# Two-layer transformer trunk with gated feed-forwards and two attention kinds

A Trainium2 kernel in Tile, and a series of changes to it. Each change is traced through the code, then its result is given.

The kernel runs six stages over 256 tokens held as two 128-row tiles in `self.x`: feed-forward, even attention, feed-forward, feed-forward, odd attention, feed-forward, with a final norm at the end. Weights arrive through `nc.sync` into `raw` tiles, and `supply` and `low` split each piece into a high part on the scalar engine and a low part on the vector engine, so that `mm` can issue three matmuls per product into a PSUM bank. Norms, rotary embedding, softmax and transposes are written as generators, which `tick` steps between matmuls according to their wait counts. Constants live in `mats` and in tiles filled by the `tables` generator during the first stage. Tile slots and tracked accesses order the engines, and PE, Activation, DVE and SP run in the order of the code.

## The inputs

The reference program's inputs, by name, type and shape:

~~~text
x: float32 [1, 256, 1024]
ffn1_norm: float32 [2, 1024]
ffn1_w_gate: float32 [2, 1024, 2816]
ffn1_w_up: float32 [2, 1024, 2816]
ffn1_w_down: float32 [2, 2816, 1024]
mix_norm: float32 [2, 1024]
ffn2_norm: float32 [2, 1024]
ffn2_w_gate: float32 [2, 1024, 2816]
ffn2_w_up: float32 [2, 1024, 2816]
ffn2_w_down: float32 [2, 2816, 1024]
even_w_in: float32 [1, 1024, 1536]
a_q_norm: float32 [1, 64]
a_k_norm: float32 [1, 64]
b_sink: float32 [1, 8]
even_w_out: float32 [1, 1024, 1024]
odd_w_qkv: float32 [1, 1024, 3072]
c_rel_bias: float32 [1, 16, 15, 31]
odd_w_out: float32 [1, 1024, 1024]
final_norm: float32 [1024]
~~~

## The kernel

This version passes the check below.

~~~python
from contextlib import ExitStack
import numpy as np
import concourse.bass as bass
import concourse.tile as tile
from concourse import mybir
F32 = mybir.dt.float32
F32R = mybir.dt.float32r
BF16 = mybir.dt.bfloat16
AF = mybir.ActivationFunctionType
ALU = mybir.AluOpType
AX = mybir.AxisListType
PSUM = bass.MemoryType.PSUM
P = 128
T = 256
NT = 2
D = 1024
KD = D // P
FF = 2816
HD = 64
GRID_W = 64
ROWS = T // GRID_W
EPS = 1e-6
THETA = 10000.0
NEG = -1e30
SCALE = HD ** -0.5
FF_CHUNKS = [512, 512, 512, 512, 384, 384]
PIECES = 15
AHEAD = 14
RATE = 0.53
EVEN_RATE = 0.48
ODD_RATE = 0.51
HELD = 4
X_WAIT = 5
R_WAIT = 3
GLU_WAIT = 5
NAT_WAIT = 2
ROPE_WAIT = 3
KB_WAIT = 6
KA_WAITS = [2, 5]
QA_WAIT = 9
EVEN_GAP = {'a': 2, 'b': 2}
ODD_GAP = [4, 3]
EVEN_WAITS = {'a': [[2, 3, 4, 0], [0, 3, 3, 1, 1, 0]], 'b': [[2, 3, 2, 0], [0, 3, 2, 0, 0, 1]]}
ODD_WAITS = [[[2, 4, 5, 4], [2, 4, 5, 3, 1, 2]], [[0, 4, 4, 4], [4, 3, 3, 5, 0, 2]]]
WARM = 4
FILL = 1
SQ_WAIT = [4, 8]
AHEAD_START = 8
FIRST = [1, 1, 2, 2, 2]
HALF = [slice(0, HD), slice(HD, P)]
BANKS = {"pj": 2, "s": 3, "o": 1, "tp": 2}
ORDERED = {
    mybir.EngineType.PE, mybir.EngineType.Activation, mybir.EngineType.DVE, mybir.EngineType.SP
}
class Piece:
    def __init__(self, raw, uses, first):
        self.raw, self.uses, self.first, self.parts = raw, uses, first, None
def constants():
    f = np.float32
    def angles(pos, dim):
        inv = f(THETA) ** (-np.arange(0, dim, 2, dtype=f) / f(dim))
        a = pos.astype(f)[:, None] * inv[None, :]
        return np.cos(a), np.sin(a)
    pos = np.arange(T)
    c1, s1 = angles(pos, HD)
    cr, sr = angles(pos // GRID_W, HD // 2)
    cc, sc = angles(pos % GRID_W, HD // 2)
    ax_c = np.concatenate([cr, cr, cc, cc], 1)
    ax_s = np.concatenate([-sr, sr, -sc, sc], 1)
    ro_c = np.concatenate([c1, c1], 1)
    ro_s = np.concatenate([-s1, s1], 1)
    tab = np.stack([ax_c, ax_s, ro_c, ro_s, ro_c * f(SCALE), ro_s * f(SCALE)], 1)
    tab = tab.reshape(NT, P, 6, HD).transpose(1, 0, 2, 3).reshape(P, NT * 6 * HD)
    ident = np.eye(P, dtype=f)
    q = np.arange(P)[:, None]
    k = np.arange(P)[None, :]
    far0 = np.where(k <= q, f(0), f(NEG))
    far1 = np.where(k >= q, f(0), f(NEG))
    col = np.arange(GRID_W)
    start = np.clip(col - 8, 0, GRID_W - 16)
    inside = (col[None, :] >= start[:, None]) & (col[None, :] < start[:, None] + 16)
    near = np.where(inside, f(0), f(NEG))
    near = np.concatenate([near, near], 0)[:, ::-1]
    mats = np.concatenate([ident, far0, far1, near], 1)
    return {
        "c_tab": np.ascontiguousarray(tab.astype(f)),
        "c_mats": np.ascontiguousarray(mats.astype(f)),
    }
class Stage:
    def __init__(self, n):
        self.n, self.hT, self.r = n, [[], []], [None, None]
class Trunk:
    def __init__(self, ctx, tc, a, out):
        self.ctx, self.tc, self.nc, self.a, self.out = ctx, tc, tc.nc, a, out
        pool = lambda name, bufs, **kw: ctx.enter_context(tc.tile_pool(name=name, bufs=bufs, **kw))
        self.one = pool("one", 1)
        self.two = pool("two", 2)
        self.ph = None
        self.raw = pool("raw", 3)
        self.wp = pool("wp", PIECES)
        self.acc = pool("acc", 1, space=PSUM)
        self.n = 0
        self.rate = RATE
        self.tasks, self.last, self.last_v = [], [], [EPS] * NT
        self.units, self.whole, self.queue, self.live, self.due, self.half = self.plan(), [], [], 0, 0, None
    def name(self, s):
        self.n += 1
        return f"{s}_{self.n}"
    def bank(self, tag):
        return self.acc.tile([P, 512], F32, tag=tag, name=self.name(tag), bufs=BANKS[tag])
    def t(self, shape, tag, bufs=1, dtype=F32):
        return self.ph.tile(shape, dtype, tag=tag, name=self.name(tag), bufs=bufs)
    def phase(self, body, *args):
        with self.tc.tile_pool(name=self.name("phase"), bufs=1, reuse_waits="tile") as self.ph:
            body(*args)
    def spawn(self, gen, wait=0):
        task = [wait, gen]
        self.tasks.append(task)
        return task
    def start(self, gen):
        task = self.spawn(gen)
        self.step(task)
        return task
    def step(self, task):
        try:
            task[0] = next(task[1])
        except StopIteration:
            self.tasks.remove(task)
            task[1] = None
    def finish(self, task):
        while task[1] is not None:
            self.tick(False)
    def tick(self, supply=True):
        self.low()
        for task in list(self.tasks):
            task[0] -= 1
            if task[0] <= 0 and task[1] is not None:
                self.step(task)
        if supply:
            self.due += self.rate
            if self.due >= 1 and self.live < AHEAD:
                self.due = min(self.due - 1, 1)
                self.supply()
    def plan(self):
        a = self.a
        def columns(w2d, spans, units=None):
            w = sum(n for _, n in spans)
            k = 0
            for nk in units or (4, 4):
                pieces, o = [], 0
                for c0, n in spans:
                    src = w2d[k * P : (k + nk) * P, c0 : c0 + n].rearrange("(k p) n -> p k n", p=P)
                    pieces.append(((slice(0, P), slice(0, nk), slice(o, o + n)), src))
                    o += n
                yield pieces, nk, w, [2]
                k += nk
        def ffn(n, l, stage):
            c0 = 0
            for w in FF_CHUNKS:
                first = FIRST if stage == 0 and c0 == 0 else None
                yield from columns(a[n + "_w_gate"][l], [(c0, w)], first)
                yield from columns(a[n + "_w_up"][l], [(c0, w)])
                c0 += w
            for f in range(0, FF // P, 2):
                src = a[n + "_w_down"][l][f * P : (f + 2) * P, :].rearrange("(k p) n -> p k n", p=P)
                yield [(slice(0, P), src)], 2, D, [2, 3 if stage == 5 else 2]
        def even():
            w_in, w_out = a["even_w_in"][0], a["even_w_out"][0]
            for spans in ([(512, 256), (1280, 256)], [(768, 512)], [(0, 512)]):
                yield from columns(w_in, spans)
            for g in (1, 0):
                for nh in range(2):
                    pieces = []
                    for s in range(2):
                        r0 = g * 512 + s * 256
                        src = w_out[r0 : r0 + 256, nh * 512 : nh * 512 + 512].rearrange("(j p) n -> p j n", p=HD)
                        pieces.append((slice(64 * s, 64 * s + 64), src))
                    yield pieces, 4, 512, [2]
        def odd():
            w_qkv, w_out = a["odd_w_qkv"][0], a["odd_w_out"][0]
            for g in range(2):
                for i in (1, 0, 2):
                    yield from columns(w_qkv, [(i * D + g * 512, 512)])
            for g in range(2):
                for nh in range(2):
                    src = w_out[g * 512 : g * 512 + 512, nh * 512 : nh * 512 + 512].rearrange("(j p) n -> p j n", p=P)
                    yield [(slice(0, P), src)], 4, 512, [2]
        yield from ffn("ffn1", 0, 0)
        yield from even()
        yield from ffn("ffn2", 0, 2)
        yield from ffn("ffn1", 1, 3)
        yield from odd()
        yield from ffn("ffn2", 1, 5)
    def load(self):
        unit = next(self.units, None)
        if unit is None:
            return
        pieces, nk, w, uses = unit
        if nk * w > 512:
            raw = self.raw.tile([P, nk, w], F32, tag="raw", name=self.name("raw"))
        else:
            raw = self.t([P, nk, w], "raw", 2)
        for sl, src in pieces:
            self.nc.sync.dma_start(raw[sl], src)
        new = [
            Piece(raw[:, k, c : min(c + 512, w)], uses[c // 512], k + c == 0) for k in range(nk) for c in range(0, w, 512)
        ]
        self.whole += new
        self.queue += new
    def supply(self):
        self.low()
        if not self.whole:
            return
        piece = self.whole.pop(0)
        if piece.first:
            self.load()
        w = piece.raw.shape[-1]
        hi = self.wp.tile([P, w], F32R, tag="hi", name=self.name("hi"))
        lo = self.wp.tile([P, w], F32R, tag="lo", name=self.name("lo"))
        self.high_part(hi, piece.raw)
        piece.parts = (hi, lo)
        self.half = piece
        self.live += 1
    def low(self):
        if self.half is not None:
            self.low_part(self.half.parts[1], self.half.raw, self.half.parts[0])
            self.half = None
    def take(self, n):
        while len(self.queue) < n:
            self.load()
        got, self.queue = self.queue[:n], self.queue[n:]
        return got
    def mm(self, ps, lh, piece, first, last, sl=slice(None)):
        while piece.parts is None:
            self.supply()
        if piece is self.half:
            self.low()
        (h, l), (wh, wl) = lh, (t[:, sl] for t in piece.parts)
        mm = self.nc.tensor.matmul
        mm(ps, h, wh, start=first, stop=False)
        mm(ps, h, wl, start=False, stop=False)
        mm(ps, l, wh, start=False, stop=last)
        piece.uses -= 1
        self.live -= piece.uses == 0
        self.tick()
    def high_part(self, hi, src):
        self.nc.scalar.activation(hi, src, AF.Copy)
    def low_part(self, lo, src, hi):
        self.nc.vector.tensor_tensor(lo, src, hi.bitcast(F32), op=ALU.subtract)
    def rstd(self, ss, n, width):
        nc = self.nc
        v = self.two.tile([P, 16], F32, tag="var", name=self.name("var"))
        nc.vector.tensor_scalar(v[:, :n], ss, 1.0 / width, EPS, op0=ALU.mult, op1=ALU.add)
        r = self.two.tile([P, 16], F32, tag=f"rstd{n}", name=self.name("rstd"), bufs=4)
        nc.gpsimd.tensor_tensor(r[:, :n], v[:, :n], self.mhalf[:, :n], op=ALU.pow)
        return r
    def row_rstd(self, tt, dest):
        nc = self.nc
        ss = self.two.tile([P, 2], F32, tag="ss", name=self.name("ss"))
        for i in range(2):
            sq = self.one.tile([P, 512], F32, tag="sq", name=self.name("sq"))
            nc.scalar.activation(sq, self.x[tt][:, i * 512 : i * 512 + 512], AF.Square, accum_out=ss[:, i : i + 1])
            yield 1
        s = self.two.tile([P, 1], F32, tag="s1", name=self.name("s1"))
        nc.vector.tensor_tensor(s, ss[:, 0:1], ss[:, 1:2], op=ALU.add)
        dest[tt] = self.rstd(s, 1, D)[:, 0:1]
    def part_h(self, tb, tt, i, k, j):
        hi = self.one.tile([P, P], F32R, tag=f"hT{tt}{k}h", name=self.name("th"))
        lo = self.one.tile([P, P], F32R, tag=f"hT{tt}{k}l", name=self.name("tl"))
        gain = self.gains[:, i * KD + k : i * KD + k + 1]
        self.nc.scalar.activation(hi, tb[:, j * P : j * P + P], AF.Copy, scale=gain)
        return hi, lo
    def part_l(self, tb, tt, i, k, j, hl):
        gain = self.gains[:, i * KD + k : i * KD + k + 1]
        self.nc.vector.scalar_tensor_tensor(
            hl[1], tb[:, j * P : j * P + P], gain, hl[0].bitcast(F32), op0=ALU.mult, op1=ALU.subtract
        )
    def prepare(self, tt, i, half, dest):
        nc = self.nc
        tb = self.bank("tp")
        for j in range(4):
            b = half * 4 + j
            nc.tensor.transpose(tb[:, j * P : (j + 1) * P], self.x[tt][:, b * P : (b + 1) * P], self.ident)
        yield 1
        his = [self.part_h(tb, tt, i, half * 4 + j, j) for j in range(4)]
        yield 1
        for j, hl in enumerate(his):
            self.part_l(tb, tt, i, half * 4 + j, j, hl)
        dest += his
    def ready(self, tt):
        while len(self.now.hT[tt]) < KD:
            self.tick(False)
        return self.now.hT[tt]
    def rstd_of(self, tt):
        while self.now.r[tt] is None:
            self.tick(False)
        return self.now.r[tt]
    def split_T(self, src, n, tag, dest):
        tb = self.turned(src, n)
        yield 1
        yield from self.split_psum(tb, n, tag, dest)
    def turned(self, src, n=4):
        tb = self.bank("tp")
        for i in range(n):
            self.nc.tensor.transpose(tb[:, i * P : (i + 1) * P], src[:, i * P : (i + 1) * P], self.ident)
        return tb
    def split_psum(self, tb, n, tag, dest):
        hi = self.t([P, n, P], f"{tag}h", 1, F32R)
        lo = self.t([P, n, P], f"{tag}l", 1, F32R)
        flat = lambda t: t.rearrange("p a b -> p (a b)")
        self.high_part(flat(hi), tb[:, : n * P])
        yield 1
        self.low_part(flat(lo), tb[:, : n * P], flat(hi))
        dest += [(hi[:, i, :], lo[:, i, :]) for i in range(n)]
    def stack_q(self, tb, tag, bufs, dest):
        X = [self.t([P, 4 * P], f"{tag}{s}", bufs, F32R) for s in range(2)]
        for s in range(2):
            self.high_part(X[s][HALF[s]], tb[HALF[s]])
        yield 1
        for s in range(2):
            self.low_part(X[s][HALF[1 - s]], tb[HALF[s]], X[s][HALF[s]])
        dest += [[X[s][:, b * P : b * P + P] for s in range(2)] for b in range(4)]
    def stack_k(self, tb, Z, X):
        for s in range(2):
            self.high_part(Z[s][HALF[s]], tb[HALF[s]])
        yield 1
        for s in range(2):
            self.nc.gpsimd.tensor_copy(X[s][HALF[1 - s]], Z[s][HALF[s]].bitcast(F32))
            self.low_part(X[s][HALF[s]], tb[HALF[s]], Z[s][HALF[s]])
    def keys_tiles(self, shape, name, bufs=1):
        Z, X = ([self.t(shape, f"{name}{kind}{s}", bufs, F32R) for s in range(2)] for kind in "zx")
        for s in range(2):
            self.nc.gpsimd.memset(Z[s][HALF[1 - s]].bitcast(F32), 0.0)
        return Z, X
    def project(self, hT, pieces, tag):
        ps = self.bank(tag)
        n = len(pieces)
        for k in range(n):
            self.mm(ps[:, : pieces[k].raw.shape[-1]], hT[k], pieces[k], k == 0, k == n - 1)
        return ps
    def add_to_x(self, tt, sl, ps, scale, last=True):
        nxt = self.next
        if nxt.n < 6:
            yield 1
        self.nc.vector.scalar_tensor_tensor(
            self.x[tt][:, sl], ps, scale, self.x[tt][:, sl], op0=ALU.mult, op1=ALU.add
        )
        if last:
            self.after(tt, sl, nxt)
    def first_gates(self, W):
        nc, now = self.nc, self.now
        ps = [self.bank("s") for _ in range(NT)]
        turned = []
        def turn(j):
            banks = [self.bank("pj" if j % 2 else "tp") for _ in range(NT)]
            for tt in range(NT):
                for i in range(2):
                    k = 2 * j + i
                    nc.tensor.transpose(banks[tt][:, i * P : i * P + P], self.x[tt][:, k * P : k * P + P], self.ident)
            return banks
        def parts(j, banks):
            for tt in range(NT):
                now.hT[tt] += [self.part_h(banks[tt], tt, 0, 2 * j + i, i) for i in range(2)]
            for i in range(2):
                self.supply()
                for tt in range(NT):
                    self.part_l(banks[tt], tt, 0, 2 * j + i, i, now.hT[tt][2 * j + i])
                self.low()
        parts(0, turn(0))
        for _ in range(FILL):
            self.warm()
        self.due = -AHEAD_START * RATE
        for tt in range(NT):
            self.spawn(self.row_rstd(tt, now.r), SQ_WAIT[tt])
        for j in range(KD // 2):
            if j + 1 < KD // 2:
                banks = turn(j + 1)
                parts(j + 1, banks)
            for k in (2 * j, 2 * j + 1):
                for tt in range(NT):
                    self.mm(ps[tt], now.hT[tt][k], W[k], k == 0, k == KD - 1)
        return ps
    def ffn(self):
        nc = self.nc
        self.rate = RATE
        gT = [[], []]
        tasks = [[], []]
        def silu(tt, w, g, s):
            yield 1
            nc.scalar.activation(s[:, :w], g[:, :w], AF.Silu, scale=self.rstd_of(tt))
        def glu(tt, ci, w, u, s):
            yield 1
            m = self.t([P, 512], "glu", 2)
            nc.vector.scalar_tensor_tensor(m[:, :w], u[:, :w], self.now.r[tt], s[:, :w], op0=ALU.mult, op1=ALU.mult)
            yield GLU_WAIT
            yield from self.split_T(m, w // P, f"g{tt}_{ci}_", gT[tt])
        for ci, w in enumerate(FF_CHUNKS):
            G = self.take(KD)
            S = []
            if self.now.n + ci == 0:
                both = self.first_gates(G)
            for tt in range(NT):
                g = both[tt] if self.now.n + ci == 0 else self.project(self.ready(tt), G, "s")
                S.append(self.t([P, 512], "silu", 2))
                self.start(silu(tt, w, g, S[tt]))
            U = self.take(KD)
            for tt in range(NT):
                u = self.project(self.now.hT[tt], U, "pj")
                tasks[tt].append(self.start(glu(tt, ci, w, u, S[tt])))
        nf = FF // P
        W = {}
        parts = [[slice(0, 512), slice(512, 1024)] for _ in range(NT)]
        if self.next.n == 6:
            self.last_gain = self.t([P, D], "last_gain")
            self.last = [self.t([P, D], f"last{tt}") for tt in range(NT)]
            self.nc.sync.dma_start(self.last_gain, self.a["final_norm"].partition_broadcast(P))
            parts[1] = [slice(0, 512), slice(512, 768), slice(768, 1024)]
        Y = [[self.bank(("o", "pj")[i] if tt == 0 else "s") for i in range(len(parts[tt]))] for tt in range(NT)]
        def use(f, tt, i):
            while len(gT[tt]) <= f:
                self.tick(False)
            sl = parts[tt][i]
            ps = Y[tt][i][:, : sl.stop - sl.start]
            at = slice(sl.start % 512, (sl.stop - 1) % 512 + 1)
            self.mm(ps, gT[tt][f], W[f][sl.start // 512], f == 0, f == nf - 1, at)
            return ps
        for f in range(nf - HELD):
            W[f] = self.take(2)
            for tt in range(NT):
                for i in range(len(parts[tt])):
                    use(f, tt, i)
        for f in range(nf - HELD, nf):
            W[f] = self.take(2)
        for tt in range(NT):
            for i, sl in enumerate(parts[tt]):
                for f in range(nf - HELD, nf):
                    ps = use(f, tt, i)
                self.start(self.add_to_x(tt, sl, ps, 0.5))
    def attend(self, qT, has_q, kT, v, has_v, tag, dest, gap, waits, norm, sink=None, bias=None, scale=None):
        nc = self.nc
        pT, sums, exs = {}, {}, {}
        def pair(tt, b0, s):
            wait = iter(waits[s])
            if s == 0:
                sums[tt, b0] = self.t([P, 2, 2], "sums", 4)
                exs[tt, b0] = None if sink is None else self.t([P, 2, 2], "es", 4)
            e = exs[tt, b0]
            S = self.scores(tt, b0, s, qT(tt), kT, sink is not None)
            yield next(wait)
            src, m, by = self.maxima(S, tt, b0, s, sink, bias, scale)
            if e is not None:
                nc.gpsimd.tensor_tensor(e[:, s, :], sink[:, s * 4 + b0 : s * 4 + b0 + 2], m, op=ALU.add)
            yield next(wait)
            p = self.exps(src, m, by, sums[tt, b0][:, s, :])
            if e is not None:
                nc.scalar.activation(e[:, s, :], e[:, s, :], AF.Exp)
            self.normalise(p, sums[tt, b0][:, s, :], None if e is None else e[:, s, :], norm)
            yield next(wait)
            tb = self.transposed(p)
            yield next(wait)
            pT[tt, b0, s] = self.t([P, 2, 2, P], "pt", 4)
            flat = pT[tt, b0, s].rearrange("p a b c -> p (a b c)")
            nc.scalar.activation(flat, tb, AF.Copy)
            if s == 0:
                return
            yield next(wait)
            O = self.bank("o")[:, : 2 * P]
            while not has_v():
                yield 1
            self.weigh(O, b0, v, pT[tt, b0, 0], pT[tt, b0, 1])
            yield next(wait)
            yield from self.split_psum(O, 2, f"{tag}{tt}{b0}", dest[tt])
        for tt in range(NT):
            for b0 in (0, 2):
                for s in range(2):
                    while not has_q(tt):
                        yield 1
                    self.start(pair(tt, b0, s))
                    yield gap
        while len(dest[NT - 1]) < 4:
            yield 1
    def weigh(self, O, b0, v, *pT):
        for i in range(2):
            for kc in range(2):
                for s in range(2):
                    self.nc.tensor.matmul(
                        O[64 * s : 64 * s + 64, i * P : i * P + P],
                        v(b0 + i, s, kc),
                        pT[s][:, i, kc, :],
                        start=(kc == 0),
                        stop=(kc == 1),
                    )
    def scores(self, tt, b0, s, qT, kT, masked):
        nc = self.nc
        S = self.bank("s").rearrange("p (h k) -> p h k", h=2)
        for i in range(2):
            q, (kz, kx) = qT[b0 + i][s], kT(b0 + i)
            nc.tensor.matmul(S[:, i, :], q, kz[s], start=True, stop=False)
            nc.tensor.matmul(S[:, i, :], q, kx[s], start=False, stop=not masked)
            if masked:
                far = 1 - tt
                nc.tensor.matmul(S[:, i, far * P : far * P + P], self.ident16, self.far[tt], start=False, stop=True)
        return S
    def maxima(self, S, tt, b0, s, sink, bias, scale):
        nc = self.nc
        m = self.t([P, 2], "m", 6)
        src, by = S, [1.0, 1.0]
        if bias is None:
            nc.vector.tensor_reduce(m, S, axis=AX.X, op=ALU.max, negate=True)
        else:
            grid = lambda t: t.rearrange("p (m k) -> p m k", k=GRID_W)
            src = self.t([P, 2, T], "p", 4)
            for i in range(2):
                nc.vector.tensor_tensor_reduce(
                    grid(src[:, i, :]), grid(S[:, i, :]), bias(tt, b0 + i, s), 1.0, NEG, ALU.add, ALU.max, m[:, i : i + 1]
                )
            mm = m
            m = self.t([P, 2], "m2", 6)
            nc.vector.tensor_scalar(m, mm, -1.0, None, op0=ALU.mult)
        if scale is not None:
            by = scale(tt, b0, s)
            mm = m
            m = self.t([P, 2], "m2", 6)
            nc.vector.tensor_tensor(m, mm, by, op=ALU.mult)
            by = [by[:, i : i + 1] for i in range(2)]
        if sink is not None:
            sk = sink[:, s * 4 + b0 : s * 4 + b0 + 2]
            mm = m
            m = self.t([P, 2], "m2", 6)
            nc.vector.scalar_tensor_tensor(m, sk, -1.0, mm, op0=ALU.mult, op1=ALU.min)
        return src, m, by
    def exps(self, src, m, by, sums):
        nc = self.nc
        p = self.t([P, 2, T], "p", 4) if src.space == PSUM else src
        for i in range(2):
            nc.scalar.activation(
                p[:, i, :], src[:, i, :], AF.Exp, bias=m[:, i : i + 1], scale=by[i], accum_out=sums[:, i : i + 1]
            )
        return p
    def normalise(self, p, sums, e, eng):
        nc = self.nc
        if e is not None:
            tot = self.t([P, 2], "tot", 6)
            nc.vector.tensor_tensor(tot, sums, e, op=ALU.add)
            sums = tot
        r = self.t([P, 2], "r", 6)
        nc.vector.reciprocal(r, sums)
        for i in range(2):
            eng.tensor_scalar(p[:, i, :], p[:, i, :], r[:, i : i + 1], 1.0, op0=ALU.mult, op1=ALU.mult)
    def transposed(self, p):
        nc = self.nc
        tb = self.bank("tp")
        for i in range(2):
            for kc in range(2):
                o = (i * 2 + kc) * P
                nc.tensor.transpose(tb[:, o : o + P], p[:, i, kc * P : kc * P + P], self.ident)
        return tb
    def rope(self, eng, dst, x, heads, axial, C, S, r=None):
        b = lambda t: t.unsqueeze(1).to_broadcast([P, heads, HD])
        t1 = self.t([P, heads, HD], f"t1_{heads}", 2)
        t2 = self.t([P, heads, HD], f"t2_{heads}", 2)
        def times(o, i, t):
            if r is None:
                eng.tensor_tensor(o, i, t, op=ALU.mult)
            else:
                eng.scalar_tensor_tensor(o, i, r, t, op0=ALU.mult, op1=ALU.mult)
        times(t1, x, b(C))
        for ax in range(axial):
            w = HD // axial
            for half in range(2):
                o = slice(ax * w + half * w // 2, ax * w + (half + 1) * w // 2)
                i = slice(ax * w + (1 - half) * w // 2, ax * w + (2 - half) * w // 2)
                times(t2[:, :, o], x[:, :, i], b(S)[:, :, o])
        if heads == 8:
            view = lambda t: t.rearrange("p (s j) d -> p s j d", s=2)
            for s in range(2):
                eng.tensor_tensor(dst[:, :, s, :], view(t1)[:, s], view(t2)[:, s], op=ALU.add)
        else:
            eng.tensor_tensor(dst, t1, t2, op=ALU.add)
    def squares(self, x, n, r):
        sq = self.t([P, n, HD], f"sq{n}", 2)
        flat = lambda t: t.rearrange("p a b -> p (a b)")
        self.nc.scalar.activation(flat(sq), flat(x), AF.Square, scale=r)
        return sq
    def head_rstd(self, sq, n):
        ss = self.t([P, n], f"ssq{n}", 2)
        self.nc.vector.tensor_reduce(ss, sq, axis=AX.X, op=ALU.add)
        return self.rstd(ss, n, HD)[:, :n]
    def even(self, sink):
        nc = self.nc
        self.rate = EVEN_RATE
        flat = lambda t: t.rearrange("p a b -> p (a b)")
        tab = {
            "a": [[self.gtab[:, tt, i, :] for i in range(4)] for tt in range(NT)],
            "b": [[self.tab[:, tt, i, :] for i in (4, 5, 2, 3)] for tt in range(NT)],
        }
        axial = {"a": 2, "b": 1}
        kT = {g: self.keys_tiles([P, T], f"kT{g}") for g in "ab"}
        vv = {g: [self.t([P, P], f"v{g}{tt}") for tt in range(NT)] for g in "ab"}
        qT = {g: [[], []] for g in "ab"}
        oT = {g: [[], []] for g in "ab"}
        by = [None, None]
        made = {"a": [], "b": []}
        def keys(g, tt, ps):
            yield 1
            r = self.rstd_of(tt)
            o = 256 if g == "b" else 0
            k = self.t([P, 2, HD], f"k{g}", 2)
            kr = self.t([P, 2, HD], f"kr{g}", 2)
            nc.scalar.activation(flat(k), ps[:, o : o + P], AF.Copy, scale=r)
            nc.scalar.activation(vv[g][tt], ps[:, o + P : o + 2 * P], AF.Copy, scale=r)
            if g == "a":
                sq = self.squares(k, 2, 1.0)
                yield KA_WAITS[0]
                n = self.head_rstd(sq, 2)
                nc.gpsimd.tensor_tensor(k, k, n.unsqueeze(2).to_broadcast([P, 2, HD]), op=ALU.mult)
                yield KA_WAITS[1]
            self.rope(nc.gpsimd, kr, k, 2, axial[g], *tab[g][tt][2:])
            yield KB_WAIT
            tb = self.bank("tp")
            nc.tensor.transpose(tb[:, :P], flat(kr), self.ident)
            yield 1
            at = slice(tt * P, tt * P + P)
            yield from self.stack_k(tb[:, :P], *([t[:, at] for t in tiles] for tiles in kT[g]))
        def queries(g, tt, ps):
            yield 1
            r = self.now.r[tt]
            x = ps.rearrange("p (a b) -> p a b", a=8)
            qr = self.t([P, 4, 2, HD], "qr", 2)
            if g == "a":
                sq = self.squares(x, 8, r)
                self.rope(nc.vector, qr, x, 8, axial[g], *tab[g][tt][:2])
                yield QA_WAIT
                n = self.head_rstd(sq, 8)
                by[tt] = self.t([P, 8], f"by{tt}")
                nc.gpsimd.tensor_scalar(by[tt], n, r, 1.0, op0=ALU.mult, op1=ALU.mult)
            else:
                self.rope(nc.vector, qr, x, 8, axial[g], *tab[g][tt][:2], r)
                yield ROPE_WAIT
            tb = self.turned(qr.rearrange("p j s d -> p (j s d)"))
            yield 1
            yield from self.stack_q(tb, f"qT{g}{tt}", 1, qT[g][tt])
        def heads(g):
            return self.attend(
                lambda tt: qT[g][tt],
                lambda tt: len(made[g]) > 2 + tt and all(task[1] is None for task in made[g][: 3 + tt]),
                lambda b: kT[g],
                lambda b, s, kc: vv[g][kc][:, s * HD : s * HD + HD],
                lambda: True,
                f"oT{g}",
                oT[g],
                EVEN_GAP[g],
                EVEN_WAITS[g],
                nc.gpsimd,
                sink=sink if g == "b" else None,
                scale=(lambda tt, b, s: by[tt][:, s * 4 + b : s * 4 + b + 2]) if g == "a" else None,
            )
        def both():
            yield from heads("b")
            yield from heads("a")
        W = self.take(KD)
        for tt in range(NT):
            ps = self.project(self.ready(tt), W, "s")
            for g in "ba":
                made[g].append(self.start(keys(g, tt, ps)))
        attention = None
        for g in "ba":
            W = self.take(KD)
            for tt in range(NT):
                ps = self.project(self.now.hT[tt], W, "pj")
                made[g].append(self.start(queries(g, tt, ps)))
                if attention is None:
                    attention = self.start(both())
        self.out_proj([oT["b"], oT["a"]], attention)
    def out_proj(self, oT, attention):
        for g in range(2):
            W = self.take(8)
            for tt in range(NT):
                ps = [self.bank("pj") for _ in range(2)]
                for half in range(2):
                    while len(oT[g][tt]) < 2 * half + 2:
                        self.tick(False)
                    for nh in range(2):
                        for k in (2 * half, 2 * half + 1):
                            self.mm(ps[nh], oT[g][tt][k], W[nh * 4 + k], k == 0, k == 3)
                        if half == 1:
                            sl = slice(nh * 512, nh * 512 + 512)
                            self.start(self.add_to_x(tt, sl, ps[nh], 1.0, g == 1))
        self.finish(attention)
    def bias_table(self, rel, h0):
        nc = self.nc
        bias = self.t([P, 4, 6, GRID_W], "bias", 3)
        for h in range(4):
            for j in range(2):
                off = (h0 + h) * 465 + (5 - j) * 31 - 48
                src = bass.AP(rel.tensor, rel.offset + off, [[1, 64], [31, 6], [1, 64]])
                nc.sync.dma_start(bias[64 * j : 64 * j + 64, h, :, :], src)
        flat = bias.rearrange("p h m k -> p (h m) k")
        nc.gpsimd.tensor_tensor(flat, flat, self.near.unsqueeze(1).to_broadcast([P, 24, GRID_W]), op=ALU.add)
        return bias
    def odd(self, rel):
        nc = self.nc
        self.rate = ODD_RATE
        oT, made, groups = [[[], []], [[], []]], [[], []], []
        rs = [None, None]
        def natural(i, tt, ps, dst):
            yield 1
            r = self.rstd_of(tt)
            if i == 0 and rs[tt] is None:
                rs[tt] = self.t([P, 1], f"rs{tt}")
                nc.vector.tensor_scalar(rs[tt], r, SCALE, None, op0=ALU.mult)
            nat = self.t([P, 512], "nat", 2)
            nc.scalar.activation(nat, ps, AF.Copy, scale=rs[tt] if i == 0 else r)
            yield NAT_WAIT
            tb = self.turned(nat)
            yield 1
            if i == 0:
                yield from self.stack_q(tb, "oqT", 3, dst)
                return
            at = slice(tt * P, tt * P + P)
            tb = tb.rearrange("p (b t) -> p b t", b=4)
            yield from self.stack_k(tb, *([t[:, :, at] for t in tiles] for tiles in dst))
        def values(tt, ps, vv):
            yield 1
            v = self.t([P, 512], f"ov{tt}", 2)
            nc.scalar.activation(v, ps, AF.Copy, scale=self.now.r[tt])
            vv.append(v)
        def heads(g, qT, kT, vv, bias):
            return self.attend(
                lambda tt: qT[tt],
                lambda tt: len(made[g]) > 2 + tt and all(task[1] is None for task in made[g][: 3 + tt]),
                lambda b: [[t[:, b, :] for t in tiles] for tiles in kT],
                lambda b, s, kc: vv[kc][:, (2 * b + s) * HD : (2 * b + s + 1) * HD],
                lambda: len(vv) == NT,
                f"ot{g}_",
                oT[g],
                ODD_GAP[g],
                ODD_WAITS[g],
                nc.vector,
                bias=lambda tt, b, s: bias[b // 2][:, 2 * (b % 2) + s, 2 - 2 * tt : 6 - 2 * tt, ::-1],
            )
        def both():
            yield from groups[0]
            while len(groups) == 1:
                yield 1
            yield from groups[1]
        for g in range(2):
            bias = [self.bias_table(rel, g * 8 + 4 * i) for i in range(2)]
            qT = [[], []]
            kT = self.keys_tiles([P, 4, T], "okT", 2)
            vv = []
            for i in (1, 0, 2):
                W = self.take(KD)
                for tt in range(NT):
                    ps = self.project(self.ready(tt), W, "pj")
                    if i == 2:
                        self.start(values(tt, ps, vv))
                        continue
                    dst = qT[tt] if i == 0 else kT
                    made[g].append(self.start(natural(i, tt, ps, dst)))
                if i == 0:
                    groups.append(heads(g, qT, kT, vv, bias))
                    if g == 0:
                        attention = self.start(both())
        self.out_proj(oT, attention)
    def after(self, tt, sl, nxt):
        nc = self.nc
        if nxt.n < 6:
            half = sl.start // 512
            self.spawn(self.prepare(tt, nxt.n, half, nxt.hT[tt]), X_WAIT)
            if half == 1:
                self.spawn(self.row_rstd(tt, nxt.r), R_WAIT)
            return
        x, w, done = self.x[tt][:, sl], sl.stop - sl.start, sl.stop == D
        sq = self.t([P, 512], "sq", 2)
        v = self.two.tile([P, 1], F32, tag="last_v", name=self.name("v"), bufs=4)
        nc.vector.tensor_tensor_reduce(sq[:, :w], x, x, 1.0 / D, self.last_v[tt], ALU.mult, ALU.add, v)
        self.last_v[tt] = v
        if done:
            r = self.two.tile([P, 1], F32, tag="last_r", name=self.name("r"))
            nc.gpsimd.tensor_tensor(r, v, self.mhalf[:, 0:1], op=ALU.pow)
        y = self.last[tt][:, sl]
        (nc.vector if done else nc.gpsimd).tensor_tensor(y, x, self.last_gain[:, sl], op=ALU.mult)
        if not done:
            return
        out = self.out.rearrange("b s d -> (b s) d")[tt * P : tt * P + P, :]
        for n in range(4):
            y = self.last[tt][:, n * 256 : n * 256 + 256]
            if n == 1:
                nc.scalar.activation(y, y, AF.Copy, scale=r)
            else:
                nc.vector.tensor_scalar(y, y, r, None, op0=ALU.mult)
        for queue, half in ((nc.sync, slice(0, 512)), (nc.scalar, slice(512, D))):
            queue.dma_start(out[:, half], self.last[tt][:, half])
    def next_stage(self):
        self.now, self.next = self.next, Stage(self.next.n + 1)
    def tables(self):
        nc = self.nc
        yield 30
        nc.sync.dma_start(self.mats[:, P:], self.a["c_mats"][:, P:])
        self.tab = self.even_pool.tile([P, NT, 6, HD], F32, tag="tab", name="tab")
        nc.sync.dma_start(self.tab, self.a["c_tab"].rearrange("p (t i d) -> p t i d", t=NT, i=6))
        m16 = self.even_pool.tile([P, 3 * P], BF16, tag="m16", name="m16")
        nc.gpsimd.tensor_copy(m16, self.mats[:, 0 : 3 * P])
        self.ident16 = m16[:, 0:P]
        self.far = [m16[:, P : 2 * P], m16[:, 2 * P : 3 * P]]
        self.sink = self.even_pool.tile([P, 8], F32, tag="sink", name="sink")
        nc.sync.dma_start(self.sink, self.a["b_sink"][0].partition_broadcast(P))
        gq = self.even_pool.tile([P, 2, HD], F32, tag="gq", name="gq")
        nc.sync.dma_start(gq[:, 0, :], self.a["a_q_norm"][0].partition_broadcast(P))
        nc.sync.dma_start(gq[:, 1, :], self.a["a_k_norm"][0].partition_broadcast(P))
        self.gtab = self.even_pool.tile([P, NT, 4, HD], F32, tag="gtab", name="gtab")
        nc.gpsimd.tensor_scalar(gq[:, 0, :], gq[:, 0, :], SCALE, 1.0, op0=ALU.mult, op1=ALU.mult)
        for tt in range(NT):
            for i in range(2):
                nc.gpsimd.tensor_tensor(self.gtab[:, tt, 2 * i, :], self.tab[:, tt, 0, :], gq[:, i, :], op=ALU.mult)
                for o in range(0, HD, 16):
                    n = o + 16 if o % 32 == 0 else o - 16
                    nc.gpsimd.tensor_tensor(
                        self.gtab[:, tt, 2 * i + 1, o : o + 16],
                        self.tab[:, tt, 1, o : o + 16],
                        gq[:, i, n : n + 16],
                        op=ALU.mult,
                    )
    def run(self):
        nc, a, one = self.nc, self.a, self.one
        zeros = one.tile([P, 512], F32, tag="sq", name="zeros")
        nc.vector.memset(zeros, 0.0)
        warm = one.tile([P, 1], F32, tag="warm", name="warm")
        nc.scalar.activation(warm, zeros[:, 0:1], AF.Silu)
        zeros = zeros.bitcast(BF16)[:, 0:512]
        self.warm = lambda: nc.tensor.matmul(self.bank("o"), zeros[:, :P], zeros, start=True, stop=True)
        for _ in range(WARM):
            self.warm()
        self.mhalf = one.tile([P, 16], F32, tag="mhalf", name="mhalf")
        nc.gpsimd.memset(self.mhalf, -0.5)
        mats = self.mats = one.tile([P, 3 * P + GRID_W], F32, tag="mats", name="mats")
        self.ident = mats[:, 0:P]
        self.near = mats[:, 3 * P :]
        self.gains = one.tile([P, 6 * KD], F32, tag="gains", name="gains")
        self.x = [one.tile([P, D], F32, tag=f"x{tt}", name=f"x{tt}") for tt in range(NT)]
        xin = a["x"].rearrange("b s d -> (b s) d")
        def load_x(tt, half):
            sl = slice(half * 512, half * 512 + 512)
            nc.sync.dma_start(self.x[tt][:, sl], xin[tt * P : tt * P + P, sl])
        self.next = Stage(0)
        def first():
            nc.sync.dma_start(mats[:, 0:P], a["c_mats"][:, 0:P])
            load_x(0, 0)
            load_x(1, 0)
            nc.sync.dma_start(self.gains, a["gains"])
            for n in range(len(FIRST)):
                if n == 3:
                    load_x(0, 1)
                    load_x(1, 1)
                self.load()
            self.next_stage()
            self.start(self.tables())
            self.ffn()
        with self.tc.tile_pool(name="tables", bufs=1, reuse_waits="tile") as self.even_pool:
            self.phase(first)
            self.next_stage()
            self.phase(self.even, self.sink)
        self.next_stage()
        self.phase(self.ffn)
        self.next_stage()
        self.phase(self.ffn)
        self.next_stage()
        self.phase(self.odd, a["c_rel_bias"][0])
        self.next_stage()
        self.phase(self.ffn)
_INS = [
    "x", "ffn1_w_gate", "ffn1_w_up", "ffn1_w_down", "ffn2_w_gate", "ffn2_w_up", "ffn2_w_down",
    "even_w_in", "a_q_norm", "a_k_norm", "b_sink", "even_w_out",
    "odd_w_qkv", "c_rel_bias", "odd_w_out", "final_norm",
]
def kernel(**inputs):
    import concourse.bacc as bacc
    from concourse.bass_utils import run_bass_kernel_spmd
    nc = bacc.Bacc("TRN2", target_bir_lowering=False, num_devices=1, dynamic_dma_scratch_size=1024)
    arrays, args = {}, {}
    given = {n: np.ascontiguousarray(inputs[n]) for n in _INS}
    given["c_rel_bias"] = np.ascontiguousarray(given["c_rel_bias"][..., ::-1])
    gains = [inputs[n][l] for l in range(2) for n in ("ffn1_norm", "mix_norm", "ffn2_norm")]
    given["gains"] = np.ascontiguousarray(np.stack(gains).reshape(6 * KD, P).T)
    for n, v in {**given, **constants()}.items():
        arrays[f"in_{n}"] = v
        args[n] = nc.dram_tensor(f"in_{n}", v.shape, mybir.dt.from_np(v.dtype), kind="ExternalInput").ap()
    out = nc.dram_tensor("out_0", (1, T, D), F32, kind="ExternalOutput").ap()
    with tile.TileContext(nc, schedule_with_timeline_sim=True) as tc, ExitStack() as ctx:
        ctx.enter_context(tc.manual_schedule(engines=ORDERED))
        Trunk(ctx, tc, args, out).run()
    r = run_bass_kernel_spmd(nc, [arrays], core_ids=[0])
    return r.results[0]["out_0"]
~~~

## The check

Each version is built for the chip and then run in the instruction-level simulator with its race detector on. The run must end, and the outputs must be finite and agree with the reference within bounds. A version can fail by a data race (a PSUM bank conflict among them), a semaphore race, a deadlock, NaN or inf, wrong values, a read of memory that it has not written, or a refusal by the build. The simulator fills memory that was never written with NaN and refuses most reads of bytes that still belong to an earlier tile. Tile gives a tile its slot at its first write; tiles of one tag take their slots in the order in which the code first writes them, while other ready work may be reordered; a deadlock over slots is found when the kernel is built.

## Change 1, to the kernel above

~~~diff
--- before.py
+++ after.py
@@ -43,7 +43,7 @@
 EVEN_WAITS = {'a': [[2, 3, 4, 0], [0, 3, 3, 1, 1, 0]], 'b': [[2, 3, 2, 0], [0, 3, 2, 0, 0, 1]]}
 ODD_WAITS = [[[2, 4, 5, 4], [2, 4, 5, 3, 1, 2]], [[0, 4, 4, 4], [4, 3, 3, 5, 0, 2]]]
 WARM = 4
-FILL = 1
+FILL = 2
 SQ_WAIT = [4, 8]
 AHEAD_START = 8
 FIRST = [1, 1, 2, 2, 2]
@@ -81,10 +81,12 @@
     inside = (col[None, :] >= start[:, None]) & (col[None, :] < start[:, None] + 16)
     near = np.where(inside, f(0), f(NEG))
     near = np.concatenate([near, near], 0)[:, ::-1]
-    mats = np.concatenate([ident, far0, far1, near], 1)
+    mats = np.concatenate([ident, near], 1)
+    far = np.concatenate([far0, far1], 1)
     return {
         "c_tab": np.ascontiguousarray(tab.astype(f)),
         "c_mats": np.ascontiguousarray(mats.astype(f)),
+        "c_far": np.ascontiguousarray(far.astype(f)),
     }
 class Stage:
     def __init__(self, n):
@@ -101,7 +103,7 @@
         self.acc = pool("acc", 1, space=PSUM)
         self.n = 0
         self.rate = RATE
-        self.tasks, self.last, self.last_v = [], [], [EPS] * NT
+        self.tasks, self.last, self.last_v, self.late = [], [], [EPS] * NT, []
         self.units, self.whole, self.queue, self.live, self.due, self.half = self.plan(), [], [], 0, 0, None
     def name(self, s):
         self.n += 1
@@ -414,7 +416,7 @@
             self.last_gain = self.t([P, D], "last_gain")
             self.last = [self.t([P, D], f"last{tt}") for tt in range(NT)]
             self.nc.sync.dma_start(self.last_gain, self.a["final_norm"].partition_broadcast(P))
-            parts[1] = [slice(0, 512), slice(512, 768), slice(768, 1024)]
+            parts[1] = [slice(0, 512), slice(512, 896), slice(896, 1024)]
         Y = [[self.bank(("o", "pj")[i] if tt == 0 else "s") for i in range(len(parts[tt]))] for tt in range(NT)]
         def use(f, tt, i):
             while len(gT[tt]) <= f:
@@ -801,7 +803,10 @@
         self.tab = self.even_pool.tile([P, NT, 6, HD], F32, tag="tab", name="tab")
         nc.sync.dma_start(self.tab, self.a["c_tab"].rearrange("p (t i d) -> p t i d", t=NT, i=6))
         m16 = self.even_pool.tile([P, 3 * P], BF16, tag="m16", name="m16")
-        nc.gpsimd.tensor_copy(m16, self.mats[:, 0 : 3 * P])
+        nc.gpsimd.tensor_copy(m16[:, 0:P], self.ident)
+        far = self.even_pool.tile([P, 2 * P], F32, tag="far", name="far")
+        nc.sync.dma_start(far, self.a["c_far"])
+        nc.gpsimd.tensor_copy(m16[:, P:], far)
         self.ident16 = m16[:, 0:P]
         self.far = [m16[:, P : 2 * P], m16[:, 2 * P : 3 * P]]
         self.sink = self.even_pool.tile([P, 8], F32, tag="sink", name="sink")
@@ -826,33 +831,32 @@
         nc, a, one = self.nc, self.a, self.one
         zeros = one.tile([P, 512], F32, tag="sq", name="zeros")
         nc.vector.memset(zeros, 0.0)
-        warm = one.tile([P, 1], F32, tag="warm", name="warm")
-        nc.scalar.activation(warm, zeros[:, 0:1], AF.Silu)
-        zeros = zeros.bitcast(BF16)[:, 0:512]
-        self.warm = lambda: nc.tensor.matmul(self.bank("o"), zeros[:, :P], zeros, start=True, stop=True)
+        zero16 = zeros.bitcast(BF16)[:, 0:512]
+        self.warm = lambda: nc.tensor.matmul(self.bank("o"), zero16[:, :P], zero16, start=True, stop=True)
         for _ in range(WARM):
             self.warm()
         self.mhalf = one.tile([P, 16], F32, tag="mhalf", name="mhalf")
         nc.gpsimd.memset(self.mhalf, -0.5)
-        mats = self.mats = one.tile([P, 3 * P + GRID_W], F32, tag="mats", name="mats")
+        mats = self.mats = one.tile([P, P + GRID_W + 6 * KD], F32, tag="mats", name="mats")
         self.ident = mats[:, 0:P]
-        self.near = mats[:, 3 * P :]
-        self.gains = one.tile([P, 6 * KD], F32, tag="gains", name="gains")
+        self.near = mats[:, P : P + GRID_W]
+        self.gains = mats[:, P + GRID_W : P + GRID_W + 6 * KD]
         self.x = [one.tile([P, D], F32, tag=f"x{tt}", name=f"x{tt}") for tt in range(NT)]
         xin = a["x"].rearrange("b s d -> (b s) d")
-        def load_x(tt, half):
-            sl = slice(half * 512, half * 512 + 512)
-            nc.sync.dma_start(self.x[tt][:, sl], xin[tt * P : tt * P + P, sl])
+        def load_x(queue, c0, c1):
+            for tt in range(NT):
+                queue.dma_start(self.x[tt][:, c0:c1], xin[tt * P : tt * P + P, c0:c1])
         self.next = Stage(0)
         def first():
-            nc.sync.dma_start(mats[:, 0:P], a["c_mats"][:, 0:P])
-            load_x(0, 0)
-            load_x(1, 0)
-            nc.sync.dma_start(self.gains, a["gains"])
+            nc.sync.dma_start(mats[:, 0 : P + GRID_W + 6 * KD], a["c_mats"])
+            load_x(nc.scalar, 0, 256)
+            warm = one.tile([P, 1], F32, tag="warm", name="warm")
+            nc.scalar.activation(warm, zeros[:, 0:1], AF.Silu)
             for n in range(len(FIRST)):
+                if n == 1:
+                    load_x(nc.sync, 256, 512)
                 if n == 3:
-                    load_x(0, 1)
-                    load_x(1, 1)
+                    load_x(nc.sync, 512, D)
                 self.load()
             self.next_stage()
             self.start(self.tables())
@@ -882,8 +886,9 @@
     given = {n: np.ascontiguousarray(inputs[n]) for n in _INS}
     given["c_rel_bias"] = np.ascontiguousarray(given["c_rel_bias"][..., ::-1])
     gains = [inputs[n][l] for l in range(2) for n in ("ffn1_norm", "mix_norm", "ffn2_norm")]
-    given["gains"] = np.ascontiguousarray(np.stack(gains).reshape(6 * KD, P).T)
-    for n, v in {**given, **constants()}.items():
+    fixed = constants()
+    fixed["c_mats"] = np.concatenate([fixed["c_mats"], np.stack(gains).reshape(6 * KD, P).T], 1)
+    for n, v in {**given, **fixed}.items():
         arrays[f"in_{n}"] = v
         args[n] = nc.dram_tensor(f"in_{n}", v.shape, mybir.dt.from_np(v.dtype), kind="ExternalInput").ap()
     out = nc.dram_tensor("out_0", (1, T, D), F32, kind="ExternalOutput").ap()
~~~

It packs `near` and the gains beside `ident` in `mats`, moves the far masks to `c_far`, reorders the opening loads and `warm`, raises `FILL` and resplits the last stage's columns. Two things are to be checked: whether the copy into `self.mats[:, P:]` in `tables` matches the new layout and is ordered against reads of `self.gains`, and whether every read of `zeros` precedes its `sq` slot's reuse.

`mats` is now [128, 240]: `ident` in columns 0 to 128, `near` in 128 to 192, the gains in 192 to 240. The host builds `c_mats` in that order, 128 + 64 + 48, and the DMA in `first` writes all 240 columns. The copy in `tables` moves columns 128 to 240 of `c_mats` into the same 112 columns, so the shapes agree and each byte receives the value it already holds. `yield 30` puts it past the 16 ticks of `first_gates`, so stage 0's gain reads are traced earlier. Both writes and all reads touch one tile, whose access history supplies the waits in both directions.

`zeros` has seven readers: one `AF.Silu` activation in `first`, four `self.warm()` calls in `run`, and `FILL` = 2 in `first_gates`. The next tile of tag `sq` comes from `row_rstd`, spawned after those calls and first stepped at ticks 4 and 8. Its slot waits for the release of `zeros`, and all seven readers stand earlier in the code, so no read meets reused bytes and no circle forms.

Verdict: it passes the check.

Result: the version passed the check.

## Change 2, to the kernel above

~~~diff
--- before.py
+++ after.py
@@ -797,7 +797,6 @@
     def tables(self):
         nc = self.nc
         yield 30
-        nc.sync.dma_start(self.mats[:, P:], self.a["c_mats"][:, P:])
         self.tab = self.even_pool.tile([P, NT, 6, HD], F32, tag="tab", name="tab")
         nc.sync.dma_start(self.tab, self.a["c_tab"].rearrange("p (t i d) -> p t i d", t=NT, i=6))
         m16 = self.even_pool.tile([P, 3 * P], BF16, tag="m16", name="m16")
~~~

It removes from `tables` the DMA that copies columns `P:` of `c_mats` into `self.mats`. Two things are to be checked: whether columns `P` to `3 * P` of `self.mats` are written before `tensor_copy` reads them into `m16`, and whether the columns behind `self.near` are written before `bias_table` adds them to `bias`.

`mats` is [128, 448]: `ident` in columns 0 to 128, the two far masks in 128 to 384, `near` in 384 to 448. With the line in `tables` gone, the only write into it is `nc.sync.dma_start(mats[:, 0:P], a["c_mats"][:, 0:P])` in `first`, which covers 128 columns. The full 448 columns of `c_mats` exist in DRAM, but 320 of them are never brought into SBUF.

`tables` resumes after 30 ticks, within the first feed-forward, and issues `nc.gpsimd.tensor_copy(m16, self.mats[:, 0 : 3 * P])`. That reads 384 columns, of which 0 to 128 are written and 128 to 384 are not. The read is of partly unwritten memory, and the kernel breaks there.

The columns behind `self.near`, 384 to 448, are a second fault: `bias_table` adds them to `bias` and nothing fills them. `bias_table` is called only from `odd`, the fifth stage, and the even attention before it already needs `m16` through `self.ident16` and `self.far`, so the copy meets its fault first.

Verdict: it reads memory that it has not written, or goes out of bounds.

Result: the version read memory that it had not written, or went out of bounds.

~~~text
RuntimeError: Attempt to read data for sbuf tensor mats_86 (id: 9) accessed memory that's partially uninitialized
~~~

## Change 3, on top of change 1

~~~diff
--- before.py
+++ after.py
@@ -781,19 +781,22 @@
         if done:
             r = self.two.tile([P, 1], F32, tag="last_r", name=self.name("r"))
             nc.gpsimd.tensor_tensor(r, v, self.mhalf[:, 0:1], op=ALU.pow)
-        y = self.last[tt][:, sl]
-        (nc.vector if done else nc.gpsimd).tensor_tensor(y, x, self.last_gain[:, sl], op=ALU.mult)
+        if sl.start and not done:
+            self.late.append(sl)
+            return
         if not done:
+            nc.gpsimd.tensor_tensor(self.last[tt][:, sl], x, self.last_gain[:, sl], op=ALU.mult)
             return
+        for part in (*self.late, sl):
+            y = self.last[tt][:, part]
+            nc.vector.tensor_tensor(y, self.x[tt][:, part], self.last_gain[:, part], op=ALU.mult)
+        self.late = []
         out = self.out.rearrange("b s d -> (b s) d")[tt * P : tt * P + P, :]
-        for n in range(4):
-            y = self.last[tt][:, n * 256 : n * 256 + 256]
-            if n == 1:
-                nc.scalar.activation(y, y, AF.Copy, scale=r)
-            else:
-                nc.vector.tensor_scalar(y, y, r, None, op0=ALU.mult)
-        for queue, half in ((nc.sync, slice(0, 512)), (nc.scalar, slice(512, D))):
-            queue.dma_start(out[:, half], self.last[tt][:, half])
+        own, other = slice(0, 704), slice(704, D)
+        nc.scalar.activation(self.last[tt][:, other], self.last[tt][:, other], AF.Copy, scale=r)
+        nc.vector.tensor_scalar(self.last[tt][:, own], self.last[tt][:, own], r, None, op0=ALU.mult)
+        for queue, part in ((nc.sync, own), (nc.scalar, other)):
+            queue.dma_start(out[:, part], self.last[tt][:, part])
     def next_stage(self):
         self.now, self.next = self.next, Stage(self.next.n + 1)
     def tables(self):
~~~

It defers the gain multiply of a middle column part through `self.late`, does it on the vector engine, and splits final scaling and output at column 704. Two things are to be checked: whether `self.late` holds only parts of the same `tt` when `done` is reached, and whether every column of `self.last[tt]` is gain-multiplied once before the scaling by `r` over `own` and `other`.

In the last stage `self.next.n` is 6, so `add_to_x` skips its `yield 1` and runs through `after` inside `self.start`. The loop over `tt` is outermost. For `tt` = 0 the parts are 0 to 512 and 512 to 1024; the second has `done` true, so nothing enters `self.late`. For `tt` = 1 the parts are 0 to 512, 512 to 896 and 896 to 1024. Only 512 to 896 has a nonzero start without `done`, so `self.late` holds that one slice when 896 to 1024 arrives, and it is emptied afterwards. It never mixes rows.

Columns 0 to 512 of each row are multiplied once by the `nc.gpsimd.tensor_tensor` line. The vector loop multiplies 512 to 1024 for `tt` = 0, and 512 to 896 then 896 to 1024 for `tt` = 1, so all 1024 columns are covered once.

The early return stands after `self.last_v[tt] = v`, so the sum of squares still includes the middle part. Scaling covers `own`, 704 columns, and `other`, 320, and tracked accesses to `self.last[tt]` order it after the multiplies and before each output DMA.

Verdict: it passes the check.

Result: the version passed the check.

## Change 4, on top of change 3

~~~diff
--- before.py
+++ after.py
@@ -802,7 +802,6 @@
     def tables(self):
         nc = self.nc
         yield 30
-        nc.sync.dma_start(self.mats[:, P:], self.a["c_mats"][:, P:])
         self.tab = self.even_pool.tile([P, NT, 6, HD], F32, tag="tab", name="tab")
         nc.sync.dma_start(self.tab, self.a["c_tab"].rearrange("p (t i d) -> p t i d", t=NT, i=6))
         m16 = self.even_pool.tile([P, 3 * P], BF16, tag="m16", name="m16")
~~~

It removes from `tables` the DMA that copies columns `P:` of `c_mats` into `self.mats`. Two things are to be checked: whether the DMA in `first` writes every column that `self.near` and `self.gains` read, and whether `m16` is filled wholly from `self.ident` and `far`, with no need of the removed copy.

In the version it starts from, `mats` is one tile of `P + GRID_W + 6 * KD` = 240 columns. `self.near` views columns 128 to 192 and `self.gains` views 192 to 240. On the host `c_mats` is the 128 identity columns, the 64 `near` columns and the 48 gain columns, in that order. The DMA in `first` names `0 : P + GRID_W + 6 * KD`, so it fills all 240 before `part_h`, `part_l` or `bias_table` is traced, and each of those reads waits on it through the tile's history. The removed line wrote columns 128 to 240 again from the same source.

`m16` has 384 columns. `nc.gpsimd.tensor_copy(m16[:, 0:P], self.ident)` fills 0 to 128 from columns of `mats` that `first` wrote. `nc.gpsimd.tensor_copy(m16[:, P:], far)` fills the other 256 from `far`, a [128, 256] tile that its own DMA loads from `c_far`. Those two copies cover everything that `scores` reads through `self.ident16` and `self.far`, and neither touches a byte that only the removed DMA supplied.

Verdict: it passes the check.

Result: the version passed the check.

## Change 5, on top of change 3

~~~diff
--- before.py
+++ after.py
@@ -802,7 +802,6 @@
     def tables(self):
         nc = self.nc
         yield 30
-        nc.sync.dma_start(self.mats[:, P:], self.a["c_mats"][:, P:])
         self.tab = self.even_pool.tile([P, NT, 6, HD], F32, tag="tab", name="tab")
         nc.sync.dma_start(self.tab, self.a["c_tab"].rearrange("p (t i d) -> p t i d", t=NT, i=6))
         m16 = self.even_pool.tile([P, 3 * P], BF16, tag="m16", name="m16")
@@ -840,26 +839,25 @@
             self.warm()
         self.mhalf = one.tile([P, 16], F32, tag="mhalf", name="mhalf")
         nc.gpsimd.memset(self.mhalf, -0.5)
-        mats = self.mats = one.tile([P, P + GRID_W + 6 * KD], F32, tag="mats", name="mats")
+        mats = self.mats = one.tile([P, 3 * P + GRID_W], F32, tag="mats", name="mats")
         self.ident = mats[:, 0:P]
-        self.near = mats[:, P : P + GRID_W]
-        self.gains = mats[:, P + GRID_W : P + GRID_W + 6 * KD]
+        self.near = mats[:, 3 * P :]
+        self.gains = one.tile([P, 6 * KD], F32, tag="gains", name="gains")
         self.x = [one.tile([P, D], F32, tag=f"x{tt}", name=f"x{tt}") for tt in range(NT)]
         xin = a["x"].rearrange("b s d -> (b s) d")
-        def load_x(queue, c0, c1):
-            for tt in range(NT):
-                queue.dma_start(self.x[tt][:, c0:c1], xin[tt * P : tt * P + P, c0:c1])
+        def load_x(tt, half):
+            sl = slice(half * 512, half * 512 + 512)
+            nc.sync.dma_start(self.x[tt][:, sl], xin[tt * P : tt * P + P, sl])
         self.next = Stage(0)
         def first():
-            nc.sync.dma_start(mats[:, 0 : P + GRID_W + 6 * KD], a["c_mats"])
-            load_x(nc.scalar, 0, 256)
-            warm = one.tile([P, 1], F32, tag="warm", name="warm")
-            nc.scalar.activation(warm, zeros[:, 0:1], AF.Silu)
+            nc.sync.dma_start(mats[:, 0:P], a["c_mats"][:, 0:P])
+            load_x(0, 0)
+            load_x(1, 0)
+            nc.sync.dma_start(self.gains, a["gains"])
             for n in range(len(FIRST)):
-                if n == 1:
-                    load_x(nc.sync, 256, 512)
                 if n == 3:
-                    load_x(nc.sync, 512, D)
+                    load_x(0, 1)
+                    load_x(1, 1)
                 self.load()
             self.next_stage()
             self.start(self.tables())
@@ -889,9 +887,8 @@
     given = {n: np.ascontiguousarray(inputs[n]) for n in _INS}
     given["c_rel_bias"] = np.ascontiguousarray(given["c_rel_bias"][..., ::-1])
     gains = [inputs[n][l] for l in range(2) for n in ("ffn1_norm", "mix_norm", "ffn2_norm")]
-    fixed = constants()
-    fixed["c_mats"] = np.concatenate([fixed["c_mats"], np.stack(gains).reshape(6 * KD, P).T], 1)
-    for n, v in {**given, **fixed}.items():
+    given["gains"] = np.ascontiguousarray(np.stack(gains).reshape(6 * KD, P).T)
+    for n, v in {**given, **constants()}.items():
         arrays[f"in_{n}"] = v
         args[n] = nc.dram_tensor(f"in_{n}", v.shape, mybir.dt.from_np(v.dtype), kind="ExternalInput").ap()
     out = nc.dram_tensor("out_0", (1, T, D), F32, kind="ExternalOutput").ap()
~~~

It removes the `self.mats[:, P:]` copy from `tables`, gives `gains` its own tile and input again, widens `mats`, restores the half-row `load_x` order and drops the `warm` activation. Two things are to be checked: whether the columns behind `self.near` are written before `bias_table` reads them, and whether `m16` gets its far masks from `c_far` without relying on columns `P` to `3 * P` of `mats`.

`mats` is 3 * 128 + 64 = 448 columns wide and `self.near` is `mats[:, 3 * P :]`, columns 384 to 448. The only write into the tile is `nc.sync.dma_start(mats[:, 0:P], a["c_mats"][:, 0:P])`, columns 0 to 128; `tables` no longer writes any. The host still packs `near` into columns 128 to 192 of `c_mats`, and no DMA fetches them. In the odd stage `bias_table` issues a `nc.gpsimd.tensor_tensor` that adds `self.near`, broadcast over 24 rows, to `flat`. All 64 columns of that operand are unwritten, so the first of its four calls reads memory that the kernel never filled.

`m16` stands apart from this. Its columns 0 to 128 come from `self.ident`, which `first` loads, and its columns 128 to 384 come from `far`, loaded from the 256 columns of `c_far`. Columns 128 to 384 of `mats` have no reader, and `self.gains` is its own tile, filled in `first`. The earlier stages therefore read only written bytes, and the kernel breaks on `mats` at the addition in `bias_table`.

Verdict: it reads memory that it has not written, or goes out of bounds.

Result: the version read memory that it had not written, or went out of bounds.

~~~text
RuntimeError: Attempt to read data for sbuf tensor mats_84 (id: 8) accessed memory that's uninitialized
~~~
